# A change to a kernel

A Trainium2 kernel in raw Bass. Each change is traced through the code before it is run; then its result is given, and at the end why.

## The inputs

From the reference program:

~~~python
D_MODEL = 1024
BATCH = 1
SEQ = 256
DEPTH = 1
HEAD_DIM = 64
FOX_HEADS = 4
MLA_HEADS = 6
DIL_HEADS = 6
MLA_Q_RANK = 384
MLA_KV_RANK = 256
MLA_NOPE_DIM = 64
MLA_ROPE_DIM = 32
MLA_QK_DIM = MLA_NOPE_DIM + MLA_ROPE_DIM
MLA_V_DIM = 64
ROT_DIM = HEAD_DIM // 4
ROPE_THETA = 500000.0
DILATED_PATTERNS = ((128, 1), (512, 4), (2048, 16))
Q_BLOCK = 128
FOX_WIDTH = FOX_HEADS * HEAD_DIM
MLA_WIDTH = MLA_HEADS * MLA_V_DIM
DIL_WIDTH = DIL_HEADS * HEAD_DIM
MIX_WIDTH = FOX_WIDTH + MLA_WIDTH + DIL_WIDTH
MEM_TOKENS = 256
MEM_HEADS = 4
MEM_WIDTH = MEM_HEADS * HEAD_DIM
N_EXPERTS = 32
TOP_K = 4
D_EXPERT = 1024
SWIGLU_ALPHA = 1.702
SWIGLU_LIMIT = 7.0
MOE_CHUNK = 512
RMS_EPS = 1e-6
IN_SPLIT_SIZES = (FOX_WIDTH, FOX_WIDTH, FOX_WIDTH, FOX_HEADS,
                  MLA_Q_RANK, MLA_KV_RANK, MLA_ROPE_DIM,
                  DIL_WIDTH, DIL_WIDTH, DIL_WIDTH)
IN_SPLIT_POINTS = tuple(int(v) for v in np.cumsum(IN_SPLIT_SIZES)[:-1])
~~~

The reference program's inputs, by name, type and shape:

~~~text
x: float32 [1, 256, 1024]
mem: float32 [1, 256, 1024]
positions: int32 [1, 256]
g_mix: float32 [1, 1024]
w_in: float32 [1, 1024, 2596]
b_forget: float32 [1, 4]
g_qa: float32 [1, 64]
g_ka: float32 [1, 64]
g_cq: float32 [1, 384]
g_ckv: float32 [1, 256]
w_uq: float32 [1, 384, 576]
w_ukv: float32 [1, 256, 768]
g_qb: float32 [1, 96]
g_kb: float32 [1, 96]
g_qc: float32 [1, 64]
g_kc: float32 [1, 64]
g_group: float32 [1, 1024]
w_out: float32 [1, 1024, 1024]
g_xmem: float32 [1, 1024]
g_mem: float32 [1, 1024]
w_mq: float32 [1, 1024, 256]
w_mkv: float32 [1, 1024, 512]
g_qm: float32 [1, 64]
g_km: float32 [1, 64]
w_mo: float32 [1, 256, 1024]
g_ffn: float32 [1, 1024]
w_router: float32 [1, 1024, 32]
b_router: float32 [1, 32]
w_e1: float32 [1, 32, 1024, 2048]
b_e1: float32 [1, 32, 2048]
w_e2: float32 [1, 32, 1024, 1024]
b_e2: float32 [1, 32, 1024]
~~~

## The kernel

This version passes the check below. Parts that the changes do not touch are left out, as marked.

~~~python
import itertools
import math
import numpy as np
import concourse.bass as bass
from concourse import mybir
F32 = mybir.dt.float32
I32 = mybir.dt.int32
ALU = mybir.AluOpType
ACT = mybir.ActivationFunctionType
AX = mybir.AxisListType
P = 128
D = 1024
T = 256
NT = T // P
KC = D // P
# ... lines 16 to 24 left out
E = 32
F = 1024
SLOTS = 64
MAX_ROUNDS = T // SLOTS
# ... lines 29 to 36 left out
    _at += _w
IN_W = _at
CHUNKS = {"cq": ("cq", "cq", 65536), "ckv": ("ckv", "kr", 77824), "qk": ("qa", "ka", 0), "vf": ("va", "fa", 16384),
          "qc": ("qc", "qc", 24704), "kc": ("kc", "kc", 36992), "vc": ("vc", "vc", 49280)}
CHUNKS = {n: (COL[a][0], COL[b][1], at) for n, (a, b, at) in CHUNKS.items()}
UNIT_NAMES = [f"{k}{h}" for k, n in (("f", FOX_H), ("m", MLA_H), ("d", DIL_H)) for h in range(n)]
# ... lines 43 to 49 stand in the diff
GROUP = 5
PER_STEP = W1_UNITS + W2_UNITS
MORE = (0, 35, 30, 35)
AT_TURN, AT_SCATTER, AT_GATHER, AT_GATHER_TURN, AT_HIDDEN = 1, (3, 5), 4, 6, 1
B_W1, B_W2, B_SCAT, B_GATHER, B_HID = 0, 2, 3, 5, 6
def build(nc, x, mem, positions, g_mix, w_in, b_forget, g_qa, g_ka, g_cq, g_ckv, w_uq, w_ukv,
          g_qb, g_kb, g_qc, g_kc, g_group, w_out, g_xmem, g_mem, w_mq, w_mkv, g_qm, g_km,
          w_mo, g_ffn, w_router, b_router, w_e1, b_e1, w_e2, b_e2, out):
    base = 16512
    def at(name, shape, off, dt=F32):
        return nc.alloc_sbuf_tensor_at(name, shape, dt, offset=base + off)
    ring = [at(f"ring{k}", [P, UNIT], 32768 * a) for k, a in enumerate((0, 1, 3, 4, 2))]
# ... lines 62 to 75 left out
    gmix_row = at("gain_mix_rows", [KC, P], 127136)
    gmix = at("gain_mix", [P, KC], 127072)
    PT2 = at("probs_T_2", [P, 2, 384], 93184)
    foxT = at("fox_T", [P, 2, 2, T], 126560)
    wukv = at("w_ukv_sb", [P, 2, MLA_H * 128], 131072)
    memx = at("mem_sb", [P, NT, D], 131072)
# ... lines 82 to 88 stand in the diff
    KVm = at("mem_kv", [P, NT, 512], 151552)
    memT = at("mem_kT", [P, 2, T], 155648)
    forget = at("forget_sums", [P, 2, T], 157696)
    SQ = at("head_squares", [P, 2, 3, T], 157696)
    qsq = at("mem_q_squares", [P, 2, T], 157696)
    qmT = at("mem_qT", [P, 2, T], 159744)
    omT = at("mem_oT", [P, 2, T], 161792)
    junk_x2 = at("squares_row", [P, D], 157696)
    Z = 163840
    X = at("x_sb", [P, NT, D], Z)
    H = at("h_sb", [P, NT, D], Z + 8192)
    OT = at("heads_T", [P, KC, T], Z + 8192)
    b1T = at("b1_T", [P, E, 16], Z + 16384)
    hot = at("hot_slot", [P, NT, SLOTS], Z + 18432)
# ... lines 103 to 107 left out
    rank_iota = at("rank_iota", [P, SLOTS], Z + 19200)
# ... lines 109 to 115 left out
    ident = at("ident", [P, P], Z + 23744)
# ... lines 117 to 132 left out
    O = Z + 29824
    hT = at("h_T", [P, KC, T], O)
    SCR = at("scratch", [P, 2560], O + 8192)
    Sb, Pb, PTb = (SCR[:, 768 * k:768 * k + 768].rearrange("p (b n) -> p b n", b=2) for k in range(3))
    Pm = at("mem_probs", [P, NT, 4 * T], O + 8192)
    junk_x1 = Pm[:, 1, :]
    rt = at("route", [P, 8, NT, 36], O + 8192)
    gate_twice = at("gate_twice", [P, NT, 3 * E], O + 10496)
    Hs = at("hidden", [P, F], O)
    xgT = at("xg_T", [P, KC // 2, 2, SLOTS], O + 4096)
    xg = at("xg_rows", [P, D // 2], O + 6144)
    glu = at("glu", [P, KC // 2, 2, SLOTS], O + 8192)
# ... lines 145 to 150 stand in the diff
    PS = nc.alloc_psum_tensor("banks", [P, 8, 512], F32)
    sems = {}
    def S(name):
        if name not in sems:
            sems[name] = nc.alloc_semaphore(name)
        return sems[name]
    V, G, A, TE = nc.vector, nc.gpsimd, nc.scalar, nc.tensor
# ... lines 158 to 161 left out
    REQ_NO = {n: k for k, n in enumerate(REQ)}
# ... lines 163 to 208 left out
    def row_cols(q):
        a = P * W1_ROWS * (q // W1_ROWS) + q % W1_ROWS
        return slice(a, a + W1_ROWS * (P - 1) + 1, W1_ROWS)
    def hidden_cols(q, par):
        return slice(2 * q + par, 2 * q + par + W2_ROWS * (P - 1) + 1, W2_ROWS)
    class Banks:
        def __init__(self, first):
            self.first, self.n = first, 0
        def next(self):
            self.n += 1
            return PS[:, self.first + (self.n - 1) % 4, :]
    made, turned_no, left_no = {}, {}, {}
    def bank_of(name):
        return PS[:, 4 + (made[name] - 1) % 4, :]
# ... lines 223 to 227 left out
    def _(pe):
        product, turn = Banks(4), Banks(0)
        held = [None] * 4
        def into(name, release=None):
            bank = product.next()
            made[name] = product.n
            slot = (product.n - 1) % 4
            for sem, count in held[slot] or ():
# ... lines 236 to 239 left out
            held[slot] = release
            return bank
        def turn_blocks(name, blocks, rows=P):
            bank = turn.next()
            turned_no[name] = turn.n
            if turn.n > 4:
                pe.wait_ge(S("turned_out"), turn.n - 4)
            for k, src in enumerate(blocks):
                ins = TE.transpose(bank[0:rows, P * k:P * k + P], src, ident[:])
            ins.then_inc(S("turned"), 1)
        def keep_busy(n):
            pe.wait_ge(S("turned_out"), turn.n - 3)
            for _ in range(n):
                TE.matmul(PS[:, turn.n % 4, 0:P], ident[:], ident[:], start=True, stop=True)
# ... lines 254 to 256 left out
        def multiply(name, lhs, rhs, n):
            bank = into(name)
            for c in range(n):
                l, r = lhs(c), rhs(c)
                ins = TE.matmul(bank[:, 0:r.shape[-1]], l, r, start=(c == 0), stop=(c == n - 1))
# ... lines 262 to 268 left out
        def scores(*names):
            banks = [into("score_" + name) for name in names]
            for a, b, q0, n in ((0, 128, 0, P), (128, 384, P, 2 * P)):
                for name, bank in zip(names, banks):
                    q, k = ATT[U_OF[name]][0:2]
                    ins = TE.matmul(bank[:, a:b], q[:, q0:q0 + P], k[:, 0:n],
# ... lines 275 to 277 left out
            if names[0][0] == "f":
                pe.wait_ge(S("mm_out"), left_no["cum"])
                for a, b, q0, n in ((0, 128, 0, P), (128, 384, P, 2 * P)):
                    for name, bank in zip(names, banks):
                        r = slice(E * U_OF[name], E * U_OF[name] + E)
                        ins = TE.matmul(bank[:, a:b], forget[r, 0, q0:q0 + P], forget[r, 1, 0:n], start=False, stop=a > 0)
# ... lines 284 to 289 left out
        def values(p):
            pe.wait_ge(S("turned_out"), turned_no["p_" + PAIRS[p][1]])
            bank = into(f"values{p}", [("v_left", 2 * p + 2)])
            for a, c, at_, (first_, last_) in ((0, 0, 0, (True, True)), (P, 0, P, (True, False)), (2 * P, 1, P, (False, True))):
                for par, name in enumerate(PAIRS[p]):
                    u = U_OF[name]
                    ins = TE.matmul(bank[64 * par:64 * par + 64, at_:at_ + P], ATT[u][2][c], probs_T(u)[:, a:a + P],
                                    start=first_, stop=last_)
            ins.then_inc(S("mm_done"), 1)
        def group_sums(g):
# ... lines 300 to 302 left out
            for t in range(NT):
                ins = TE.matmul(bank[:, t:t + 1], SQ[:, s, 0, t * P:(t + 1) * P], U[:, 2, 0:1], start=True, stop=True)
# ... lines 305 to 313 left out
        for _ in range(4):
            TE.matmul(PS[:, 3, 0:P], ident[:], ident[:], start=True, stop=True)
        pe.wait_ge(S("g_mix_in"), 16)
        bank = turn.next()
        turned_no["gmix"] = turn.n
        TE.transpose(bank[:, 0:KC], gmix_row[:], ident[0:KC, 0:KC]).then_inc(S("turned"), 1)
        pe.wait_ge(S("x0_in"), 16)
        turn_rows("x", X, 0)
        def latent_q(t, part):
            if part == 0:
                into(f"cq{t}")
            for c in range(4 * part, 4 * part + 4):
                ins = TE.matmul(bank_of(f"cq{t}")[:, 0:Q_RANK], rows(t)(c), win["cq"][:, c, :], start=(c == 0),
# ... lines 327 to 329 left out
        pe.wait_ge(S("turned_out"), turned_no["x01"])
# ... lines 331 to 336 left out
        pe.wait_ge(S("turned_out"), turned_no["x11"])
# ... lines 338 to 341 left out
        bank = turn.next()
        turned_no["gains"] = turn.n
        pe.wait_ge(S("turned_out"), turn.n - 4)
        TE.transpose(bank[:, 0:3 * KC], g_rows[:], ident[0:3 * KC, 0:3 * KC]).then_inc(S("turned"), 1)
# ... lines 346 to 355 left out
        pe.wait_ge(S("turned_out"), turned_no["ckv"])
# ... lines 357 to 371 left out
        def forget_sums():
# ... lines 373 to 375 left out
            TE.matmul(bank[:, 0:P], logs[0], U[:, 0, :], start=True, stop=True)
            TE.matmul(bank[:, P:2 * P], logs[0], U[:, 2, :], start=True, stop=False)
            TE.matmul(bank[:, P:2 * P], logs[1], U[:, 0, :], start=False, stop=True).then_inc(S("mm_done"), 1)
        into("cum")
        pe.wait_ge(S("w_in_qc_in"), 16)
        bank = into("qc0")
        for c in range(KC):
            if c == KC - 1:
                forget_sums()
            ins = TE.matmul(bank[:, 0:384], rows(0)(c), win["qc"][:, c, :], start=(c == 0), stop=(c == KC - 1))
        ins.then_inc(S("mm_done"), 1)
        pe.wait_ge(S("turned_out"), turned_no["fox1"])
# ... lines 388 to 403 left out
        pe.wait_ge(S("turned_out"), turned_no["mla12"])
# ... lines 405 to 420 left out
        pe.wait_ge(S("turned_out"), turned_no["mem01"])
# ... lines 422 to 424 left out
        pe.wait_ge(S("turned_out"), turned_no["mem11"])
# ... lines 426 to 435 left out
        pe.wait_ge(S("turned_out"), turned_no["dil1b"])
# ... lines 437 to 467 left out
        def queries(t):
            bank = into(f"q{t}", [("q_left", t + 1)])
            for j in range(2):
                for c in range(KC):
                    if j == 0 and c % 4 == 0:
                        pe.wait_ge(S("turned_out"), turned_no[f"x1_{t}{c // 4}"])
                    ins = TE.matmul(bank[:, P * j:P * j + P], wmq[:, c, P * j:P * j + P], hT[:, c, t * P:(t + 1) * P],
                                    start=(c == 0), stop=(c == KC - 1))
            ins.then_inc(S("mm_done"), 1)
        def query_sums(t):
            pe.wait_ge(S("q_squared"), t + 1)
            bank = into(f"ss{t}")
            for j in range(2):
                ins = TE.matmul(bank[:, j:4:2], qsq[:, j, t * P:(t + 1) * P], halves, start=True, stop=True)
            ins.then_inc(S("mm_done"), 1)
        def mem_scores(t):
            pe.wait_ge(S("q_left"), t + 1)
            banks = [into(f"s{par}{t}", [("mem_exped", 4 * t + 2 * par + 2)]) for par in range(2)]
            for j in range(2):
                for par in range(2):
                    r = 64 * par
                    ins = TE.matmul(banks[par][:, T * j:T * j + T], qmT[r:r + 64, j, t * P:(t + 1) * P],
# ... lines 490 to 496 left out
        def mem_values(t):
            pe.wait_ge(S("turned_out"), turned_no[f"pm{t}1"])
            bank = into(f"o{t}", [("o_left", t + 1)])
            for j in range(2):
                for c in range(2):
                    for par in range(2):
                        a = 256 + 64 * (2 * j + par)
                        b = 512 * par + 256 * j + P * c
                        ins = TE.matmul(bank[64 * par:64 * par + 64, P * j:P * j + P], KVm[:, c, a:a + 64],
                                        H[:, t, b:b + P], start=(c == 0), stop=(c == 1))
# ... lines 507 to 511 left out
        def route(t):
            bank = turn.next()
            turned_no[f"parts{t}"] = turn.n
            pe.wait_ge(S("turned_out"), turn.n - 4)
            for half in range(2):
                pe.wait_ge(S("turned_out"), turned_no[f"x2_{t}{half}"])
                for k in range(4):
                    c = 4 * half + k
                    ins = TE.matmul(bank[E * k:E * k + E, 0:P], router_w[:, c, :], hT[:, c, t * P:(t + 1) * P],
                                    start=(half == 0), stop=(half == 1))
            ins.then_inc(S("turned"), 1)
        def logits(t):
            bank = into(f"router{t}")
            pe.wait_ge(S("turned_out"), turned_no[f"parts{t}"])
            TE.matmul(bank[:, 0:E], parts[:, t, :], spread[:], start=True, stop=True).then_inc(S("mm_done"), 1)
        merge("d", 0, 0)
        merge("d", 0, 1)
        merge("d", 1, 0)
        turn_x("x1_", "wd", 0)
        merge("d", 1, 1)
        pe.wait_ge(S("w_mq_scaled"), 1)
        queries(0)
        turn_x("x1_", "wd", 1)
# ... lines 535 to 547 stand in the diff
        pe.wait_ge(S("w_mo_in"), 16)
        mem_values(0)
        mem_out(0, 0)
        mem_out(0, 1)
        turn_probs(1)
        turn_x_half("x2_", "mo", 0, 0)
# ... lines 554 to 565 left out
        keep_busy(5)
        bank = into("ranks")
        pe.wait_ge(S("mask_ready"), 1)
        TE.matmul(bank[:, 0:E], U[:, 1, :], mask[:, 0, 0:E], start=True, stop=True)
        TE.matmul(bank[:, E:2 * E], U[:, 2, :], mask[:, 0, 0:E], start=True, stop=False)
        pe.wait_ge(S("mask_ready"), 2)
        TE.matmul(bank[:, E:2 * E], U[:, 1, :], mask[:, 1, 0:E], start=False, stop=True).then_inc(S("mm_done"), 1)
        bank = into("count", [("counted", 1)])
# ... lines 574 to 589 stand in the diff
                                    H[:, t, 512 * h:512 * h + 512], start=(t == 0), stop=(t == NT - 1))
            ins.then_inc(S("gathered"), 1)
        def turn_gathered(i):
            pe.wait_ge(S("xg_out"), i + 1)
            for q in range(KC // 2):
                ins = TE.transpose(PS[:, B_GATHER, P * q:P * q + P], xg[:, row_cols(q)], ident[:])
            ins.then_inc(S("xg_turned"), 1)
        def turn_hot(i):
            pe.wait_ge(S("added"), NT * (i + 1))
            pe.wait_ge(S("hotg_made"), i + 1)
            for t in range(NT):
                ins = TE.transpose(PS[:, B_SCAT, t * P:(t + 1) * P], hotg[:, t, :], ident[:])
            ins.then_inc(S("hot_turned"), 1)
        def scatter(i, t, first=B_SCAT):
            pe.wait_ge(S("hotT_out"), i + 1)
            pe.wait_ge(S("y_out"), i + 1)
            if t and first == B_SCAT:
                pe.wait_ge(S("added"), NT * (i + 1) + t)
            for h in range(2):
                a = SLOTS * h
                ins = TE.matmul(PS[:, first + h, :], hotT[a:a + SLOTS, t * P:(t + 1) * P], Ys[a:a + SLOTS, :],
                                start=True, stop=True)
            ins.then_inc(S("scattered"), 1)
        def give_biases(t):
# ... lines 614 to 619 left out
            for b in range(2):
                r = slice(64 * b, 64 * b + E)
                ins = TE.matmul(PS[:, B_SCAT + b, :], rt_gateT[r, t * P:(t + 1) * P], b2s[r, :], start=True, stop=True)
            ins.then_inc(S("scattered"), 1)
        def multiply_w1(i, units, c):
            u, j = c // W1_ROWS, c % W1_ROWS
            slot, loads, halved = units(u)
            if j == 0:
# ... lines 628 to 634 stand in the diff
            left = xgT[:, c % 4, c // 4, :]
            for b in range(2):
                for h in range(2):
                    ins = TE.matmul(PS[SLOTS * h:SLOTS * h + SLOTS, B_W1 + b, :], left,
# ... lines 639 to 646 stand in the diff
                if c == 0:
                    pe.wait_ge(S(f"landed{slot}"), 16 * loads)
                elif last and (c % 2 == 0 or c == KC - 1):
                    pe.wait_ge(S(f"last_landed{c}"), 16)
                elif c == KC // 2:
                    pe.wait_ge(S(f"rest_landed{slot}"), 16 * halved)
                if c == 0:
                    pe.wait_ge(S("act_ready"), i + 1)
                    if not (isinstance(i, int) and i == 0):
                        pe.wait_ge(S("y_out"), i)
                for h in range(2):
                    ins = TE.matmul(PS[SLOTS * h:SLOTS * h + SLOTS, B_W2, :], actT[:, c % 4, c // 4, :],
                                    ring[slot][:, D * c + 512 * h:D * c + 512 * h + 512],
                                    start=(c == 0), stop=(c == KC - 1))
                if c % 4 == 3:
                    ins.then_inc(S("w2_used"), 1)
        def turn_hidden(i):
            pe.wait_ge(S("hidden_out"), i + 1)
            if not (isinstance(i, int) and i == 0):
                pe.wait_ge(S("lin_summed"), i)
            for par in range(2):
                for q in range(KC // 2):
                    ins = TE.transpose(PS[:, B_HID + par, P * q:P * q + P],
                                       Hs[:, hidden_cols(q, par)], ident[:])
# ... lines 671 to 681 stand in the diff
                    turn_hot(i - 2)
                if c in AT_SCATTER:
                    scatter(i - 2, AT_SCATTER.index(c))
                if c == AT_GATHER and not end:
# ... lines 686 to 705 stand in the diff
            if c == AT_GATHER:
                gather(1)
            if c == AT_GATHER_TURN:
                turn_gathered(1)
        give_biases(0)
        for c in range(KC):
            multiply_w1(1, first(2), c)
            if c == 1:
                pe.wait_ge(S("more_known"), 1)
                turn_hidden(0)
            if c == AT_GATHER:
                gather(2)
            if c == AT_GATHER_TURN:
                turn_gathered(2)
        for k in range(KC // 2):
            multiply_w2(0, first(4), k)
            if k == 0:
                give_biases(1)
            if k == AT_HIDDEN:
                turn_hidden(1)
        groups = pe.value_load(more_groups[0:1, 0:1], min_val=0, max_val=sum(MORE) // GROUP) + (E - 2) // GROUP
        nn = GROUP * groups + 2
        with pe.Fori(0, groups - 1) as g:
# ... lines 729 to 735 stand in the diff
        multiply_w2(nn - 1, last_units, 1, last=True)
        scatter(nn - 2, 1)
        multiply_w2(nn - 1, last_units, 2, last=True)
        turn_hot(nn - 1)
        multiply_w2(nn - 1, last_units, 3, last=True)
# ... lines 741 to 743 left out
    def _(sp):
# ... lines 745 to 758 left out
        sp.wait_ge(S("mm_done"), made["qk1"])
        sp.dma_start(wmkv[:], w_mkv[0].rearrange("(c p) n -> p c n", p=P)).then_inc(S("w_mkv_in"), 16)
        sp.wait_ge(S("mm_done"), made["ukv11"])
        sp.dma_start(memx[:], mem[0].rearrange("(t p) d -> p t d", p=P)).then_inc(S("mem_in"), 16)
        sp.wait_ge(S("mm_done"), made["kc1"])
        sp.dma_start(wout[:], w_out[0].rearrange("(c p) n -> p c n", p=P)).then_inc(S("w_out_in"), 16)
        def load_w1(e, u, slot):
            sp.dma_start(ring[slot][:], w1_v[e, u]).then_inc(S(f"landed{slot}"), 16)
# ... lines 767 to 772 stand in the diff
            a = slice(HALF * half, HALF * half + HALF)
            sp.dma_start(ring[slot][:, a], w2_v[e, :, a]).then_inc(S(f"{('', 'rest_')[half]}landed{slot}"), 16)
        w1_v = w_e1[0].rearrange("e (c p j) n -> e c p (j n)", p=P, j=W1_ROWS)
        w2_v = w_e2[0].rearrange("e (p j) n -> e p (j n)", j=W2_ROWS)
        sp.wait_ge(S("mm_done"), made["vc1"])
        load_w1_half(0, 1, 1, 1)
        sp.wait_ge(S("turned"), turned_no["mem11"])
        sp.dma_start(wmq[:], w_mq[0].rearrange("(c p) n -> p c n", p=P)).then_inc(S("w_mq_in"), 16)
        sp.wait_ge(S("turned"), turned_no["dil1b"])
        sp.dma_start(wmo[:], w_mo[0].rearrange("(c p) n -> p c n", p=P)).then_inc(S("w_mo_in"), 16)
        sp.dma_start(router_w[:], w_router[0].rearrange("(c p) n -> p c n", p=P)).then_inc(S("router_in"), 16)
# ... lines 784 to 801 stand in the diff
        sp.wait_ge(S("rows_gained"), 2 * NT)
        load_w1_half(1, 1, 1, 3)
        def wait_used(g, n):
# ... lines 805 to 823 stand in the diff
                            load_w2_half(i - 1, half, slot)
                    continue
                if n < RING:
                    wait_used(g - 1, n + PER_STEP * GROUP - RING)
# ... lines 828 to 834 stand in the diff
                        else:
                            load_w2_half(w2_e, half, slot)
                elif r < W1_UNITS:
                    load_w1(w1_e, r, slot)
                else:
                    load_w2(w2_e, slot)
        load_group(0, first=True)
        sp.wait_ge(S("more_known"), 1)
        groups = sp.value_load(more_groups[0:1, 0:1], min_val=0, max_val=sum(MORE) // GROUP) + (E - 2) // GROUP
        with sp.Fori(1, groups - 1) as g:
            load_group(g)
        load_group(groups - 1, end=True)
        wait_used(groups - 1, PER_STEP * GROUP - RING)
        for c, b in ((0, 2), (2, 4), (4, 6), (6, 7), (7, 8)):
            a = slice(D * c, D * b)
            sp.dma_start(ring[0][:, a], w2_v[E - 1, :, a]).then_inc(S(f"last_landed{c}" if c else "landed0"), 16)
        for k in range(2 * NT):
            t, a = k // 2, slice(512 * (k % 2), 512 * (k % 2) + 512)
# ... lines 853 to 856 left out
    def _(pool):
# ... lines 858 to 862 left out
        link(G.memset(ident[:], 0.0))
        G.affine_select(out=ident[:], in_=ident[:], pattern=[[-1, P]], compare_op=ALU.not_equal, fill=1.0,
# ... lines 865 to 947 left out
        pool.wait_ge(S("turned_out"), turned_no["gains"])
# ... lines 949 to 955 left out
        G.iota(iota[:], pattern=[[0, 2], [1, SLOTS]], base=0, channel_multiplier=0,
               allow_small_or_imprecise_dtypes=True)
        G.iota(rank_iota[:], pattern=[[1, SLOTS]], base=1, channel_multiplier=0, allow_small_or_imprecise_dtypes=True)
# ... lines 959 to 962 left out
        for t in range(NT):
            for half in range(2):
                a = slice(512 * half, 512 * half + 512)
                pool.wait_ge(S("mm_out"), left_no[f"mo{t}{half}"])
                G.tensor_tensor(H[:, t, a], X[:, t, a], gain0[:, a], ALU.mult).then_inc(S("rows_gained"), 1)
        pool.wait_ge(S("tables_clear"), 1)
        pool.wait_ge(S("tables_made"), 1)
        def hot_for_gather(i):
            pool.wait_ge(S("gathered"), i)
            G.tensor_copy(pick[:, 0, :], slot_of[:, :, bass.ds(i, 1)].rearrange("p t a -> p (t a)"))
            pool.drain()
            for t in range(NT):
                ins = G.tensor_scalar(hot[:, t, :], iota[:, 0:SLOTS], pick[:, 0, t:t + 1], y2[t],
                                      ALU.is_equal, ALU.mult)
            ins.then_inc(S("hot_made"), 1)
        def hot_for_scatter(i, first=False):
            if not first:
# ... lines 980 to 989 left out
        hot_for_scatter(0, first=True)
# ... lines 991 to 998 left out
    def _(act):
        turned = Banks(0)
        squares_n = [0]
        act.dma_start(gmix_row[:], g_mix[0].rearrange("(c p) -> c p", p=P)).then_inc(S("g_mix_in"), 16)
        for k, g in enumerate((g_group, g_xmem, g_ffn)):
# ... lines 1004 to 1006 left out
        def leave(name, out_ap, k, cols, rows=P):
            src = turned.next()
            assert turned.n == turned_no[name]
            act.wait_ge(S("turned"), turned.n)
            A.copy(out_ap, src[0:rows, 0:cols] if k is None else
                   src[0:rows, 0:cols].rearrange("p (a b) -> p a b", a=k)).then_inc(S("turned_out"), 1)
        def square(name, pieces):
# ... lines 1014 to 1017 left out
            for out_ap, in_ap, col in pieces:
                ins = A.activation(out_ap, in_ap, ACT.Square, accum_out=col) if col is not None else \
                    A.activation(out_ap, in_ap, ACT.Square)
            ins.then_inc(S("squared"), 1)
        def turned_rows(name, t):
            for half in range(2):
                leave(f"{name}{t}{half}", hT[:, 4 * half:4 * half + 4, t * P:(t + 1) * P], 4, 512)
        scored = [0]
        def p_leaves(name):
            u = U_OF[name]
            freed = probs_T_freed(u)
            if freed is not None:
                act.wait_ge(S("mm_done"), made[f"values{freed}"])
            leave("p_" + name, probs_T(u), None, 384)
        def values_leave(p):
# ... lines 1033 to 1035 left out
            act.wait_ge(S("mm_done"), made[f"values{p}"])
            A.activation(OT[:, p, :], src_, ACT.Copy, scale=ggroup[:, p:p + 1]).then_inc(S("v_left"), 1)
            if g == "d" and p == first_:
                act.wait_ge(S("mm_done"), made["sums_f"])
            A.activation(SQ[:, "fmd".index(g) % 2, p - first_, :], src_, ACT.Square).then_inc(S("v_left"), 1)
        def exps(name):
# ... lines 1042 to 1044 left out
            for t, (a, b) in enumerate([(0, cols - 256), (cols - 256, cols)]):
                c = 2 * (u % 2) + t
                ins = A.activation(Pb[:, u % 2, a:b], Sb[:, u % 2, a:b], ACT.Exp, bias=rowmax[:, c:c + 1],
                                   accum_out=rowsum[:, 2 * (u % 4) + t:2 * (u % 4) + t + 1])
            ins.then_inc(S("exped"), 1)
        leave("gmix", gmix[:], None, KC)
# ... lines 1051 to 1053 left out
        for _ in range(2 * NT):
            turned.next()
# ... lines 1056 to 1059 left out
        A.activation(rope[:, 5], rope[:, 3], ACT.Sin, scale=0.5)
        A.activation(rope[:, 4], rope[:, 3], ACT.Sin).then_inc(S("sines"), 1)
        src = turned.next()
        act.wait_ge(S("turned"), turned_no["gains"])
        act.wait_ge(S("turned_out"), turned_no["x11"])
        A.copy(ggroup, src[:, 0:KC])
        A.copy(gcol[:].rearrange("p k c -> p (k c)"), src[:, KC:3 * KC]).then_inc(S("turned_out"), 1)
# ... lines 1067 to 1074 left out
        for t in range(NT):
            leave(f"cq{t}", cqT[:, :, t * P:(t + 1) * P], 3, Q_RANK)
        leave("ckv", ckvT[:], 2, 512)
# ... lines 1078 to 1082 left out
        leave("fox0", foxT[:, 0], 2, 512)
        leave("fox1", foxT[:, 1], 2, 512)
        act.wait_ge(S("forget_abs"), 1)
        A.activation(fe, fe, ACT.Exp, scale=-1.0).then_inc(S("forget_exped"), 1)
        act.wait_ge(S("forget_exped"), 1)
        A.activation(fe, fe, ACT.Ln, bias=1.0).then_inc(S("forget_log"), 1)
        act.wait_ge(S("mem_in"), 16)
        square("mem", [(H[:, t, :], memx[:, t, :], cols_of(0, "mem")[:, t:t + 1]) for t in range(NT)])
# ... lines 1091 to 1099 left out
        for w in range(2):
            for pair in range(3):
                leave(f"mla{w}{pair}", mlaT[0:QK, w, 2 * pair:2 * pair + 2, :], 2, 512, QK)
# ... lines 1103 to 1115 left out
        act.wait_ge(S("mm_done"), made["vc1"])
# ... lines 1117 to 1126 left out
        for w in range(2):
            leave(f"dil{w}a", dilT[:, w, 0:2, :], 2, 512)
            leave(f"dil{w}b", dilT[:, w, 2, :], None, 256)
# ... lines 1130 to 1144 left out
        leave("mem_kT", memT[:], 2, 512)
# ... lines 1146 to 1148 left out
        def query_squares(t):
            act.wait_ge(S("q_left"), t + 1)
            A.activation(qsq[:, :, t * P:(t + 1) * P], qmT[:, :, t * P:(t + 1) * P],
                         ACT.Square).then_inc(S("q_squared"), 1)
        def mem_exps(t):
            act.wait_ge(S("probs_scaled"), t + 1)
            for par in range(2):
                for j in range(2):
                    k = 4 * t + 2 * par + j
                    A.activation(Pm[:, t, 512 * par + T * j:512 * par + T * j + T],
                                 bank_of(f"s{par}{t}")[:, T * j:T * j + T], ACT.Exp, bias=q_bias[:, k:k + 1],
                                 scale=q_y[:, k:k + 1], accum_out=q_sum[:, k:k + 1]).then_inc(S("mem_exped"), 1)
        def probs_leave(t):
            for par in range(2):
                leave(f"pm{t}{par}", H[:, t, 512 * par:512 * par + 512], None, 512)
# ... lines 1164 to 1166 left out
        act.wait_ge(S("mm_done"), made["wd01"])
# ... lines 1168 to 1170 left out
        act.wait_ge(S("mm_done"), made["wd11"])
        turned_rows("x1_", 1)
        square_row("x1_1", 1, "wd11", junk_x1)
        def o_leaves(t):
            act.wait_ge(S("mm_done"), made[f"o{t}"])
            A.copy(omT[:, :, t * P:(t + 1) * P],
# ... lines 1177 to 1183 stand in the diff
        probs_leave(1)
        square_row("x2_0", 0, "mo01", junk_x2[:])
        o_leaves(1)
        act.wait_ge(S("mm_done"), made["q1"])
        turned_rows("x2_", 0)
        leave("parts0", parts[:, 0, :], None, P)
        act.wait_ge(S("squared"), squares_n[0])
        for half in range(2):
            act.wait_ge(S("mm_out"), left_no[f"mo1{half}"])
            ins = A.activation(junk_x2[:, 512 * half:512 * half + 512], X[:, 1, 512 * half:512 * half + 512], ACT.Square,
# ... lines 1194 to 1196 left out
            leave(f"x2_1{half}", hT[:, 4 * half:4 * half + 4, P:2 * P], 4, 512)
        leave("parts1", parts[:, 1, :], None, P)
        act.wait_ge(S("logits_ready"), 1)
        for t in range(NT):
            ins = A.activation(rt[:, 4, t, 0:E], rt[:, 0, t, 0:E], ACT.Exp, bias=rt[:, 2, t, 0:1])
        ins.then_inc(S("gates_exped"), 1)
        def gates_leave():
            act.wait_ge(S("gates_turned"), 1)
            A.copy(rt_gateT[0:3 * E, :], PS[0:3 * E, B_HID, 0:T]).then_inc(S("gateT_out"), 1)
        def xg_leaves(i):
            act.wait_ge(S("gathered"), i + 1)
            if not (isinstance(i, int) and i == 0):
                act.wait_ge(S("xg_turned"), i)
            A.copy(xg[:], PS[:, B_GATHER, :]).then_inc(S("xg_out"), 1)
# ... lines 1211 to 1220 stand in the diff
        def gate_leaves(i):
            act.wait_ge(S("glu_ready"), i + 1)
            if not (isinstance(i, int) and i == 0):
                act.wait_ge(S("act_ready"), i)
            A.activation(sig[:], glu[:], ACT.Sigmoid, scale=ALPHA).then_inc(S("sig_ready"), 1)
        def y_leaves(i):
            act.wait_ge(S("w2_used"), W2_HALVES * (i + 1))
            act.wait_ge(S("scattered"), NT * (i + 1))
            A.copy(Ys[:], PS[:, B_W2, :]).then_inc(S("y_out"), 1)
# ... lines 1230 to 1237 stand in the diff
        xgT_leaves(1)
        gate_leaves(0)
        xg_leaves(2)
        hidden_leaves(1)
        xgT_leaves(2)
        nn = act.value_load(more_i[0:1, 0:1], min_val=0, max_val=sum(MORE)) + E
        with act.Fori(2, nn - 1) as i:
# ... lines 1245 to 1247 left out
            xg_leaves(i + 1)
            hidden_leaves(i)
            xgT_leaves(i + 1)
# ... lines 1251 to 1260 left out
    def _(dve):
# ... lines 1262 to 1275 left out
        def take(name):
            bank = product.next()
            assert made[name] == product.n
# ... lines 1279 to 1339 left out
        def score(name):
# ... lines 1341 to 1350 left out
            for t, (a, e) in enumerate([(0, cols - 256), (cols - 256, cols)]):
# ... lines 1352 to 1361 left out
        def values(p):
            product.next()
        def group_roots(g, count):
            a = slice(2 * "fmd".index(g), 2 * "fmd".index(g) + 2)
# ... lines 1366 to 1380 left out
        dve.wait_ge(S("turned_out"), turned_no["gmix"])
        for t in range(NT):
            for half in range(2):
                n = turned_no[f"x{t}{half}"]
                dve.wait_ge(S("turned"), n)
                V.tensor_tensor(hT[:, 4 * half:4 * half + 4, t * P:(t + 1) * P],
                                PS[:, (n - 1) % 4, :].rearrange("p (c n) -> p c n", c=4),
                                gmix[:, 4 * half:4 * half + 4].unsqueeze(2).to_broadcast([P, 4, P]),
                                ALU.mult).then_inc(S("turned_out"), 1)
# ... lines 1390 to 1392 left out
        link(V.tensor_reduce(spread[:], ident[:].rearrange("p (g e) -> p e g", e=E), AX.X, ALU.add))
# ... lines 1394 to 1406 left out
        link(V.scalar_tensor_tensor(out=r, in0=kf, scalar=-c1, in1=ang, op0=ALU.mult, op1=ALU.add))
        link(V.scalar_tensor_tensor(out=r, in0=kf, scalar=-c2, in1=r, op0=ALU.mult, op1=ALU.add))
        link(V.scalar_tensor_tensor(out=r, in0=kf, scalar=-c3, in1=r, op0=ALU.mult, op1=ALU.add))
# ... lines 1410 to 1436 left out
        link(V.scalar_tensor_tensor(out=gk[:], in0=SG["g_km"], scalar=HD ** -0.5, in1=SG["g_qm"],
                                    op0=ALU.mult, op1=ALU.mult))
# ... lines 1439 to 1578 left out
        def query_roots(t):
            a = slice(4 * t, 4 * t + 4)
# ... lines 1581 to 1602 left out
        def mem_peaks(t):
            a = slice(4 * t, 4 * t + 4)
# ... lines 1605 to 1634 left out
        product.next()
# ... lines 1636 to 1642 left out
        product.next()
# ... lines 1644 to 1652 left out
        link(V.scalar_tensor_tensor(out=rank[:, :, 0:E], in0=b[:, 0:2 * E].rearrange("p (t e) -> p t e", t=NT),
                                    scalar=1.0, in1=mask[:, :, 0:E], op0=ALU.add, op1=ALU.mult))
        dve.sem_inc(S("mm_out"), 1)
        dve.wait_ge(S("tables_clear"), 1)
        for t in range(NT):
            ins = V.tensor_scalar(hot[:, t, :], rank_iota[:], rank[:, t, 0:1], y2[t], ALU.is_equal, ALU.mult)
        ins.then_inc(S("hot_made"), 1)
        V.tensor_scalar(slot_of[:, :, 0:E], rank[:, :, 0:E], -1.0, None, ALU.add)
        V.tensor_scalar(rt[:, 2, :, 0:1], top[:, :, 4:5], -1.0, None, ALU.mult).then_inc(S("logits_ready"), 1)
        for r in range(1, MAX_ROUNDS):
            V.tensor_scalar(slot_of[:, :, E * r:E * r + E], rank[:, :, 0:E], -1.0 - SLOTS * r, None, ALU.add)
# ... lines 1664 to 1666 left out
        link(V.reciprocal(rt[:, 2, :, 9], rt[:, 2, :, 8]))
        V.tensor_tensor(gate[:, :, 0:E], ex[:, :, 0:E], rt[:, 2, :, 9:10].to_broadcast([P, NT, E]),
                        ALU.mult).then_inc(S("gate_ready"), 1)
        dve.wait_ge(S("gate_ready"), 1)
        V.tensor_copy(gate_twice[:, :, 0:E], gate[:, :, 0:E])
        V.tensor_copy(gate_twice[:, :, 2 * E:], gate[:, :, 0:E]).then_inc(S("gates_doubled"), 1)
        for r in range(MAX_ROUNDS):
            ins = V.tensor_copy(gate_of[:, :, E * r:E * r + E], gate[:, :, 0:E])
        ins.then_inc(S("tables_made"), 1)
        most = rt[:, 2, 0, 12:20]
        b = take("count")
        V.tensor_reduce(most[:, 0:1], b[:, 0:E], AX.X, ALU.max).then_inc(S("counted"), 1)
        dve.wait_ge(S("counted"), 1)
        for r in range(1, MAX_ROUNDS):
            ins = V.tensor_scalar(most[:, r:r + 1], most[:, 0:1], SLOTS * r + 0.5, float(MORE[r]), ALU.is_gt, ALU.mult)
        link(ins)
        link(V.tensor_tensor(most[:, 4:5], most[:, 1:2], most[:, 2:3], ALU.add))
        link(V.tensor_tensor(most[:, 4:5], most[:, 4:5], most[:, 3:4], ALU.add))
        V.tensor_copy(more_i, most[:, 4:5])
        V.tensor_scalar(more_groups, most[:, 4:5], 1.0 / GROUP, None, ALU.mult).then_inc(S("more_known"), 1)
        def add(i, t, first=B_SCAT):
            dve.wait_ge(S("scattered"), NT * (i + 1) + t + 1)
            V.tensor_tensor(X[:, t, :], X[:, t, :], PS[:, first:first + 2, :].rearrange("p b n -> p (b n)"),
                            ALU.add).then_inc(S("added"), 1)
        def glu_sum(i):
            bias = [b1T[:, bass.ds(i % E, 1), par:16:2].rearrange("p a (h q) -> p (a q) h", h=2).unsqueeze(3)
                    .to_broadcast([P, KC // 2, 2, SLOTS]) for par in range(2)]
            hidden = [PS[:, B_HID + par, :].rearrange("p (q h s) -> p q h s", q=KC // 2, h=2) for par in range(2)]
# ... lines 1695 to 1705 left out
                                   op1=ALU.mult).then_inc(S("glu_lin_ready"), 1)
        def activate(i):
            n = i + 1
            dve.wait_ge(S("sig_ready"), n)
            dve.wait_ge(S("glu_lin_ready"), n)
# ... lines 1711 to 1717 stand in the diff
        nn = dve.value_load(more_i[0:1, 0:1], min_val=0, max_val=sum(MORE)) + E
        with dve.Fori(2, nn) as i:
            glu_sum(i - 1)
            activate(i - 1)
            for t in range(NT):
# ... lines 1723 to 1727 left out
        for t in range(NT):
            dve.wait_ge(S("added"), NT * nn)
            dve.wait_ge(S("scattered"), NT * nn + t + 1)
            first = (B_SCAT, B_W1)[t]
            for half in range(2):
                a = slice(512 * half, 512 * half + 512)
                V.tensor_tensor(X[:, t, a], X[:, t, a], PS[:, first + half, :], ALU.add).then_inc(S("half_done"), 1)
    block.__exit__(None, None, None)
_INS = ["x", "mem", "positions", "g_mix", "w_in", "b_forget", "g_qa", "g_ka", "g_cq", "g_ckv", "w_uq", "w_ukv",
        "g_qb", "g_kb", "g_qc", "g_kc", "g_group", "w_out", "g_xmem", "g_mem", "w_mq", "w_mkv", "g_qm", "g_km",
        "w_mo", "g_ffn", "w_router", "b_router", "w_e1", "b_e1", "w_e2", "b_e2"]
_OUTS = [((1, T, D), "float32")]
def kernel(**inputs):
# ... lines 1741 to 1750 left out
    for i, (shape, dtype) in enumerate(_OUTS):
# ... lines 1752 to 1757 left out
~~~

## The check

Each version is built for the chip and then run in the instruction-level simulator with its race detector on. The run must end, and the outputs must be finite and agree with the reference within bounds. A version can fail by a data race, a semaphore race, a deadlock, NaN or inf, wrong values, a read of memory that it has not written, or a refusal by the build. The simulator fills memory that was never written with NaN and refuses most reads of bytes that still belong to an earlier tile.

## Change 1, to the kernel above

~~~diff
--- before.py
+++ after.py
@@ -43,7 +43,7 @@
 U_OF = {n: u for u, n in enumerate(UNIT_NAMES)}
 W1_ROWS, W2_ROWS = 4, 8
 W1_UNITS, W2_UNITS = KC // W1_ROWS, F // P // W2_ROWS
-W1_HALVES, W2_HALVES = 2 * W1_UNITS, 2 * W2_UNITS
+W2_HALVES = 2 * W2_UNITS
 UNIT = 2 * F * W1_ROWS
 HALF = UNIT // 2
 RING = 5
@@ -82,7 +82,6 @@
     wmq = at("w_mq_sb", [P, KC, 256], 131072)
     wuq = at("w_uq_sb", [P, 3, MLA_H * QK], 139264)
     rtmp = at("rope_tmp", [P, 2, 2, MLA_H, ROPE], 139264)
-    b1s = at("b1_rows", [E, 2 * F], 81920)
     wmo = at("w_mo_sb", [P, 2, D], 139264)
     rope = at("rope_tab", [P, 8, NT, 16], 146176)
     gain0 = at("gains", [P, D], 147456)
@@ -145,6 +144,7 @@
     lin = at("lin", [P, KC // 2, 2, SLOTS], O + 10240)
     sig = at("sig", [P, KC // 2, 2, SLOTS], O + 12288)
     actT = at("act_T", [P, KC // 2, 2, SLOTS], O + 14336)
+    b1s = at("b1_rows", [P, 2 * F // 4], O + 12288)
     Ys = at("y_sb", [P, D // 2], O + 16384)
     b2s = at("b2_sb", [P, D // 2], O + 16384)
     rt_gateT = at("gate_T", [P, T], Z + 24256)
@@ -535,13 +535,6 @@
         query_sums(0)
         mem_scores(0)
         queries(1)
-        pe.wait_ge(S("b1_in"), 16)
-        bank = turn.next()
-        turned_no["b1"] = turn.n
-        pe.wait_ge(S("turned_out"), turn.n - 4)
-        for k in range(16):
-            ins = TE.transpose(bank[:, E * k:E * k + E], b1s[:, k:k + 16 * (P - 1) + 1:16], ident[0:E, 0:E])
-        ins.then_inc(S("turned"), 1)
         turn_probs(0)
         query_sums(1)
         mem_scores(1)
@@ -574,16 +567,33 @@
         assert product.n % 4 in (0, 1), product.n
         TE.matmul(bank[:, 0:E], U[:, 2, :], mask[:, 0, 0:E], start=True, stop=False)
         TE.matmul(bank[:, 0:E], U[:, 2, :], mask[:, 1, 0:E], start=False, stop=True).then_inc(S("mm_done"), 1)
-        keep_busy(4)
+        keep_busy(2)
         def turn_gates():
             pe.wait_ge(S("gates_doubled"), 1)
             for t in range(NT):
                 ins = TE.transpose(PS[0:3 * E, B_HID, P * t:P * t + P], gate_twice[:, t, :], ident[:])
             ins.then_inc(S("gates_turned"), 1)
+        def gather_first():
+            pe.wait_ge(S("hot_made"), 1)
+            made["first_bank"] = 3 if turn.n % 4 == 2 else 2
+            for half, bank, name in ((0, B_GATHER, "first_gathered"), (1, made["first_bank"], "gathered")):
+                for t in range(NT):
+                    for h in range(2):
+                        a = 512 * h + 256 * half
+                        ins = TE.matmul(PS[SLOTS * h:SLOTS * h + SLOTS, bank, 0:256], hot[:, t, :], H[:, t, a:a + 256],
+                                        start=(t == 0), stop=(t == NT - 1))
+                ins.then_inc(S(name), 1)
+        def turn_first():
+            pe.wait_ge(S("xg_out"), 1)
+            for q in range(KC // 2):
+                ins = TE.transpose(PS[:, made["first_bank"] if q // 2 else B_GATHER, P * (q % 2):P * (q % 2) + P],
+                                   xg[:, row_cols(q)], ident[:])
+                if q == 1:
+                    ins.then_inc(S("first_half_turned"), 1)
+            ins.then_inc(S("xg_turned"), 1)
         def gather(i):
             pe.wait_ge(S("hot_made"), i + 1)
-            if not (isinstance(i, int) and i == 0):
-                pe.wait_ge(S("xgT_out"), i)
+            pe.wait_ge(S("xgT_out"), i)
             for t in range(NT):
                 for h in range(2):
                     ins = TE.matmul(PS[SLOTS * h:SLOTS * h + SLOTS, B_GATHER, :], hot[:, t, :],
@@ -628,7 +638,9 @@
                 pe.wait_ge(S(f"landed{slot}"), 16 * loads)
             if j == W1_ROWS // 2:
                 pe.wait_ge(S(f"rest_landed{slot}"), 16 * halved)
-            if c == 0:
+            if isinstance(i, int) and i == 0 and c in (0, 2):
+                pe.wait_ge(S("xgT_half_out" if c == 0 else "xgT_out"), 1)
+            elif c == 0:
                 pe.wait_ge(S("xgT_out"), i + 1)
                 if not (isinstance(i, int) and i == 0):
                     pe.wait_ge(S("hidden_out"), i)
@@ -639,8 +651,7 @@
                                     ring[slot][:, 2 * F * j:2 * F * j + 2 * F]
                                     .rearrange("p (m r) -> p m r", r=16)[:, 64 * b:64 * b + 64, 8 * h:8 * h + 8],
                                     start=(c == 0), stop=(c == KC - 1))
-            if j % 2:
-                ins.then_inc(S("w1_used"), 1)
+            ins.then_inc(S("w1_used"), 1)
         def multiply_w2(i, units, pair, last=False):
             for c in (2 * pair, 2 * pair + 1):
                 slot, loads, halved = units(0)
@@ -671,11 +682,16 @@
             ins.then_inc(S("hidden_turned"), 1)
         def first(n):
             return lambda k: (n + k, 1, 1)
-        def of_group(g, n, halved=2):
-            return lambda k: ((n + k) % RING, 3 * g + ((n + k) // RING + 2), halved)
+        def of_group(g, n, end=False):
+            return lambda k: unit_of(g, (n + k) // RING, (n + k) % RING, end)
+        def unit_of(g, turn_, slot, end):
+            loads = 3 * g + (turn_ + 2)
+            halved = turn_ + 4 if end else 2 + min(turn_, 1)
+            return (slot, loads + 1, halved + 1) if slot == 0 else (slot, loads, halved)
         def step(g, q, end=False):
             i = GROUP * g + (2 + q)
-            w1, w2 = (of_group(g, n, 3 if end else 2) for n in (PER_STEP * q, PER_STEP * q + W1_UNITS))
+            w1, w2 = (of_group(g, n, end) for n in (PER_STEP * q, PER_STEP * q + W1_UNITS))
+            end = end and q == GROUP - 1
             for c in range(KC):
                 multiply_w1(i, w1, c)
                 if c == AT_TURN:
@@ -686,20 +702,17 @@
                     gather(i + 1)
                 if c == AT_GATHER_TURN and not end:
                     turn_gathered(i + 1)
-            if end:
-                turn_hidden(i)
             for k in range(KC // 2):
                 multiply_w2(i - 1, w2, k)
-                if end and k == 1:
+                if k == (0 if end else AT_HIDDEN):
+                    turn_hidden(i)
+                if end and k == 2:
                     turn_hot(i - 1)
-                elif k == AT_HIDDEN:
-                    turn_hidden(i)
         pe.wait_ge(S("turned_out"), turn.n)
         pe.wait_ge(S("mm_out"), len(left_no))
         pe.wait_ge(S("rows_gained"), 2 * NT)
-        gather(0)
-        keep_busy(2)
-        turn_gathered(0)
+        gather_first()
+        turn_first()
         turn_gates()
         for c in range(KC):
             multiply_w1(0, first(0), c)
@@ -729,7 +742,7 @@
             for q in range(GROUP):
                 step(g, q)
         for q in range(GROUP):
-            step(groups - 1, q, end=q == GROUP - 1)
+            step(groups - 1, q, end=True)
         last_units = of_group(groups, 0)
         multiply_w2(nn - 1, last_units, 0, last=True)
         scatter(nn - 2, 0)
@@ -767,6 +780,9 @@
         def load_w1_half(e, u, half, slot):
             a = slice(HALF * half, HALF * half + HALF)
             sp.dma_start(ring[slot][:, a], w1_v[e, u, :, a]).then_inc(S(f"{('', 'rest_')[half]}landed{slot}"), 16)
+        def load_w1_row(e, j):
+            a = slice(2 * F * j, 2 * F * j + 2 * F)
+            sp.dma_start(ring[0][:, a], w1_v[e, 0, :, a]).then_inc(S(f"{('', 'rest_')[j // 2]}landed0"), 16)
         def load_w2(e, slot):
             sp.dma_start(ring[slot][:], w2_v[e]).then_inc(S(f"landed{slot}"), 16)
         def load_w2_half(e, half, slot):
@@ -784,18 +800,18 @@
         sp.wait_ge(S("mm_done"), made["mem_v1"])
         load_w1_half(0, 0, 0, 0)
         sp.wait_ge(S("mm_done"), made["values7"])
-        sp.dma_start(b1s[:], b_e1[0]).then_inc(S("b1_in"), 16)
         for half in range(2):
             load_w1_half(1, 0, half, 2)
-        load_w2_half(0, 0, 4)
+        for half in range(2):
+            load_w2_half(0, half, 4)
         sp.wait_ge(S("mm_done"), made["wd11"])
         load_w1_half(0, 0, 1, 0)
         load_w1_half(0, 1, 0, 1)
-        sp.wait_ge(S("turned"), turned_no["b1"])
-        load_w2_half(0, 1, 4)
         sp.wait_ge(S("turned"), turned_no["pm11"])
         for h in range(2):
             sp.dma_start(b2s[64 * h:64 * h + E, :], b_e2[0, :, 512 * h:512 * h + 512]).then_inc(S("b2_in"), 16)
+        for b in range(4):
+            sp.dma_start(b1s[E * b:E * b + E, :], b_e1[0, :, 512 * b:512 * b + 512]).then_inc(S("b1_in"), 16)
         sp.wait_ge(S("mm_done"), made["mo11"])
         load_w1_half(1, 1, 0, 3)
         sp.wait_ge(S("squared"), REQ_NO["x2_1"] + 1)
@@ -805,19 +821,38 @@
             i = GROUP * g + (2 + n // PER_STEP)
             r = n % PER_STEP
             if r < W1_UNITS:
-                sp.wait_ge(S("w1_used"), W1_HALVES * i + 2 * (r + 1))
+                sp.wait_ge(S("w1_used"), KC * i + W1_ROWS * (r + 1))
             else:
                 sp.wait_ge(S("w2_used"), W2_HALVES * i)
+        def wait_half_used(n, half):
+            i, r = 2 + n // PER_STEP, n % PER_STEP
+            if r < W1_UNITS:
+                sp.wait_ge(S("w1_used"), KC * i + W1_ROWS * r + 2 * (half + 1))
+            else:
+                sp.wait_ge(S("w2_used"), W2_HALVES * (i - 1) + half + 1)
         def load_group(g, first=False, end=False):
             for n in range(PER_STEP * GROUP):
                 i = GROUP * g + (2 + n // PER_STEP)
                 r, slot = n % PER_STEP, n % RING
+                if first and n == 0:
+                    for j in range(W1_ROWS):
+                        sp.wait_ge(S("w1_used"), j + 1)
+                        load_w1_row(i, j)
+                    continue
                 if first and n < RING:
                     for half in range(2):
                         if n < 2 * W1_UNITS:
-                            sp.wait_ge(S("w1_used"), 2 * n + half + 1)
+                            sp.wait_ge(S("w1_used"), W1_ROWS * n + 2 * (half + 1))
                         else:
                             sp.wait_ge(S("w2_used"), half + 1)
+                        if r < W1_UNITS:
+                            load_w1_half(i, r, half, slot)
+                        else:
+                            load_w2_half(i - 1, half, slot)
+                    continue
+                if first and n < 2 * RING:
+                    for half in range(2):
+                        wait_half_used(n - RING, half)
                         if r < W1_UNITS:
                             load_w1_half(i, r, half, slot)
                         else:
@@ -828,7 +863,7 @@
                 else:
                     wait_used(g, n - RING)
                 w1_e, w2_e = (j % E if first else bass.ds(j % E, 1) for j in (i, i - 1))
-                if end and n // PER_STEP == GROUP - 1:
+                if end:
                     for half in range(2):
                         if r < W1_UNITS:
                             load_w1_half(w1_e, r, half, slot)
@@ -1177,7 +1212,6 @@
                    bank_of(f"o{t}")[:, 0:2 * P].rearrange("p (j n) -> p j n", j=2)).then_inc(S("o_left"), 1)
         mem_exps(0)
         query_squares(1)
-        leave("b1", b1T[:].rearrange("p e k -> p k e"), 16, 512)
         probs_leave(0)
         o_leaves(0)
         mem_exps(1)
@@ -1211,10 +1245,10 @@
         def xgT_leaves(i):
             act.wait_ge(S("xg_turned"), i + 1)
             if not (isinstance(i, int) and i == 0):
-                act.wait_ge(S("w1_used"), W1_HALVES * i)
+                act.wait_ge(S("w1_used"), KC * i)
             A.copy(xgT[:].rearrange("p q h s -> p (q h s)"), PS[:, B_GATHER, :]).then_inc(S("xgT_out"), 1)
         def hidden_leaves(i):
-            act.wait_ge(S("w1_used"), W1_HALVES * (i + 1))
+            act.wait_ge(S("w1_used"), KC * (i + 1))
             if not (isinstance(i, int) and i == 0):
                 act.wait_ge(S("hidden_turned"), i)
             A.copy(Hs[:], PS[:, B_W1:B_W1 + 2, :].rearrange("p b n -> p (b n)")).then_inc(S("hidden_out"), 1)
@@ -1230,8 +1264,14 @@
         def hot_leaves(i):
             act.wait_ge(S("hot_turned"), i + 1)
             A.copy(hotT[:], PS[:, B_SCAT, 0:T]).then_inc(S("hotT_out"), 1)
-        xg_leaves(0)
-        xgT_leaves(0)
+        for half, name in enumerate(("first_gathered", "gathered")):
+            act.wait_ge(S(name), 1)
+            ins = A.copy(xg[:, 256 * half:256 * half + 256], PS[:, (B_GATHER, made["first_bank"])[half], 0:256])
+        ins.then_inc(S("xg_out"), 1)
+        for half, name in enumerate(("first_half_turned", "xg_turned")):
+            act.wait_ge(S(name), 1)
+            A.copy(xgT[:, 2 * half:2 * half + 2].rearrange("p q h s -> p (q h s)"),
+                   PS[:, (B_GATHER, made["first_bank"])[half], 0:256]).then_inc(S(("xgT_half_out", "xgT_out")[half]), 1)
         gates_leave()
         xg_leaves(1)
         hidden_leaves(0)
@@ -1711,7 +1751,11 @@
             if not (isinstance(i, int) and i == 0):
                 dve.wait_ge(S("w2_used"), W2_HALVES * i)
             V.tensor_tensor(actT[:], lin[:], sig[:], ALU.mult).then_inc(S("act_ready"), 1)
+        dve.wait_ge(S("b1_in"), 64)
+        V.transpose(b1T[:].rearrange("p e k -> p k e"),
+                    b1s[:].rearrange("p (a k) -> p k a", k=16)).then_inc(S("b1_turned"), 1)
         add(-1, 0)
+        dve.wait_ge(S("b1_turned"), 1)
         glu_sum(0)
         activate(0)
         add(-1, 1)
~~~

### Trace

1. The hunks, in order.
   - `W1_HALVES` goes.
   - `b1s` moves from 81920 to `O + 12288` as `[128, 512]`.
   - PE loses the sixteen b1 transposes, and ACT loses `leave("b1", …)`.
   - `keep_busy` shrinks.
   - `gather_first` and `turn_first` replace `gather(0)` and `turn_gathered(0)`, using bank 5 plus bank 2 or 3 and the semaphores `first_gathered`, `first_half_turned` and `xgT_half_out`.
   - `w1_used` now rises once per `c`.
   - `unit_of` gives new landed counts.
   - The end step moves `turn_hidden` and `turn_hot`.
   - SP loads both halves of slot 4 early, b1 late, slot 0 by rows, and more units by halves.
   - DVE transposes b1 into `b1T`.

2. Space and lifetime of `b1s`. It covers O+12288 to O+14336, exactly `sig`, and lies inside `Pm[:, 1, :]` (O+12288 to O+16384). The DMAs follow `sp.wait_ge(S("turned"), turned_no["pm11"])`, so PE has finished reading the t=1 probabilities. `junk_x1` squares come earlier on ACT than `mem_exps(1)`. `rt` ends at O+10496 and `gate_twice` at O+11264, both below. Could `sig` be written too early? `gate_leaves(0)` needs `glu_ready`, given by `glu_sum(0)`, which follows `dve.wait_ge(S("b1_turned"), 1)`. That closes the overlap.

3. Values of b1. Partition 32b+e holds `b_e1[e, 512b:512b+512]`. The input view is `[P,16,32]`, so block k takes element 16a+k from partition 32b+e and puts it at partition 32b+a, column e. The result is b1[e, 16(32b+a)+k]. The old transposes read `k + 16p`, and p=32b+a gives the same element. Four DMAs raise `b1_in` to 64, and the wait asks for all 64. SBUF to SBUF in 32x32 blocks is VectorE's transpose form in the Trainium skill's Vector page; the skill does not say how the builder takes a 3-D pattern.

4. Removed b1 turn. `turn.next()` disappears on PE together with its ACT `leave`, so `assert turned.n == turned_no[name]` still pairs. Later banks shift by one on both sides, because ACT derives them from the same numbers. The removed wait `turned_no["b1"]` also delayed the second half of slot 4.

5. Slot 4 is `ring4` at 65536; its second half is 81920 to 98304. `PT2` sits at 93184 to 96256. Is it still read when SP writes? The load now follows `mm_done >= made["values7"]`. There are sixteen units, hence pairs 0 to 7, and mm_done counts products in order, so the probability reads of values7 and of every product before it are finished. Chunks cq and ckv end at 87040 and belong to early products. `wout` is consistent with 16384 to 49152, since the pieces of slots 0 and 1 wait for `wd11`. Some allocations are left out, and nothing printed conflicts.

6. `gather_first`. PE has waited for all `turned_out`, `mm_out` and `rows_gained`. Half 0 writes bank 5 columns 0:256 from H columns 512h to 512h+256; half 1 writes bank 2 or 3 from the next 256. `count` is in bank 7 or 4 by the product assertion, so neither bank is live. Each h owns its own quadrants, with t=0 start and t=1 stop, so no group's bits are cleared by the other. ACT copies to xg columns 0:256 and 256:512, which equals the old layout. `gathered` is raised by the second half only, so the pool's overwrite of `hot` is late enough.

7. `turn_first`. After `xg_out >= 1`, q=0,1 go to bank 5 and q=2,3 to `first_bank`, each at columns 0 and 128. ACT reads bank 5 after `first_half_turned` while PE writes another bank, so no PSUM collision arises. The copies fill `xgT[:, 0:2]` and `xgT[:, 2:4]`. `multiply_w1(0)` at c=0,1 uses q=0,1 after `xgT_half_out`; c=2 waits for `xgT_out >= 1`; c=4,5 reuse q=0,1 with h=1. `gather(1)` at c=4 waits for `xgT_out >= 1`, so bank 5 is free. If `first_bank` is 3, `give_biases(0)` comes after that c=2 wait too; bank 2 is next written by `multiply_w2(0)`, later still.

8. `w1_used`. Each step gives 8. `xgT_leaves(1)` waits 8, `hidden_leaves(0)` waits 8, and `wait_used` uses 8i+4(r+1). Slot 0 row j is replaced after j+1 increments. n=1 halves wait 6 and 8; n=2 waits 10 and 12; n=3 waits 14 and 16; n=4 waits `w2_used` 1 and 2. For n=5, `wait_half_used(0, …)` waits 18 and 20, the halves of step 2's first unit. For n=7, n'=2 waits `w2_used` 3 and 4, from w2(1). All match their readers.

9. Landed counts. Initially every slot has 1 and 1. In group 0, slot 0 gains two landed and two rest pieces, reaching 3/3; other slots reach 2/2. Turn 1 by halves gives 4/4 and 3/3; turn 2, loaded whole, gives 5/4 and 4/3. `unit_of` gives exactly these. Does turn 0 of g=1 wait for too little with halved 2? The rest semaphore already stands at 3, and the whole load is covered by landed 5 (slot 0: 6). A middle group, g=3 turn 1, asks 12 for an ordinary slot: 4 after group 0, then 3 each from groups 1 and 2, then 2 in this one, which is 12. The end group adds one rest per turn: 4, 5, 6 ordinary and 5, 6, 7 for slot 0, matching `turn_ + 4` and its increment. `last_units` asks slot 0 for 3·groups+3: 3·groups+2 earlier loads plus the final piece. With `last`, c=4 takes the `last_landed` branch, so its halved value is unused.

10. End step. PE runs w2(nn-2) k=0, then `turn_hidden(nn-1)`, then k=1,2, `turn_hot(nn-2)`, k=3. k=0 needs `act_ready` from step nn-2, which depends on the earlier hidden turn. `turn_hidden` needs `hidden_out`, fed by completed W1, and `lin_summed` from nn-2. `turn_hot` needs `added` 2(nn-1), reached by the adds of nn-3. No printed dependency returns to a later PE instruction; ACT's tail is left out.

11. Weighing. The riskiest access is the early DMA over `PT2`, closed by `made["values7"]`; next is `b1s` over `sig`, closed by `b1_turned`. Residual doubt lies in the 3-D transpose operand and the omitted allocations. The counts, banks and layouts agree, so a pass is forecast.

Verdict before the run: it passes the check (chance of passing: 79 in 100).

### Result

The version passed the check. It also gave the right result on a Trainium2 chip.

## Why change 1 passed

A near version failed with a data race:

~~~text
PsumBankConflict: PSUM bank conflict (core 0): Activation READ(banks) and the earlier DVE READ(banks) both use PSUM bank 5, partitions 0-31, and nothing orders them: the earlier instruction is DVE instruction #374 and engine Activation is only synchronized with DVE instructions through #360.
Prior Instruction I-4125 : DVE TensorCopy wait:S[gathered]>=1 out=[dt.float32@xg_rows_126_set+256:[[512, 128], [1, 256]]] in=[dt.float32@banks_set+2816:[[4096, 128], [1, 256]]]  update:S[xg_rest_out]++1
Current Instruction I-3293 : ACT TensorCopy wait:S[gathered]>=1 out=[dt.float32@xg_rows_126_set:[[512, 128], [1, 256]]] in=[dt.float32@banks_set+2560:[[4096, 128], [1, 256]]]  update:S[xg_out]++1
~~~

From that version to this one (the hunks that bear on the fault; 2 others are left out):

~~~diff
--- before.py
+++ after.py
@@ -574,8 +574,25 @@
                 ins = TE.transpose(PS[0:3 * E, B_HID, P * t:P * t + P], gate_twice[:, t, :], ident[:])
             ins.then_inc(S("gates_turned"), 1)
+        def gather_first():
+            pe.wait_ge(S("hot_made"), 1)
+            made["first_bank"] = 3 if turn.n % 4 == 2 else 2
+            for half, bank, name in ((0, B_GATHER, "first_gathered"), (1, made["first_bank"], "gathered")):
+                for t in range(NT):
+                    for h in range(2):
+                        a = 512 * h + 256 * half
+                        ins = TE.matmul(PS[SLOTS * h:SLOTS * h + SLOTS, bank, 0:256], hot[:, t, :], H[:, t, a:a + 256],
+                                        start=(t == 0), stop=(t == NT - 1))
+                ins.then_inc(S(name), 1)
+        def turn_first():
+            pe.wait_ge(S("xg_out"), 1)
+            for q in range(KC // 2):
+                ins = TE.transpose(PS[:, made["first_bank"] if q // 2 else B_GATHER, P * (q % 2):P * (q % 2) + P],
+                                   xg[:, row_cols(q)], ident[:])
+                if q == 1:
+                    ins.then_inc(S("first_half_turned"), 1)
+            ins.then_inc(S("xg_turned"), 1)
         def gather(i):
             pe.wait_ge(S("hot_made"), i + 1)
-            if not (isinstance(i, int) and i == 0):
-                pe.wait_ge(S("xgT_out"), i)
+            pe.wait_ge(S("xgT_out"), i)
             for t in range(NT):
                 for h in range(2):
@@ -585,10 +602,6 @@
         def turn_gathered(i):
             pe.wait_ge(S("xg_out"), i + 1)
-            if isinstance(i, int) and i == 0:
-                pe.wait_ge(S("xg_rest_out"), 1)
             for q in range(KC // 2):
                 ins = TE.transpose(PS[:, B_GATHER, P * q:P * q + P], xg[:, row_cols(q)], ident[:])
-                if isinstance(i, int) and i == 0 and q == 1:
-                    ins.then_inc(S("first_half_turned"), 1)
             ins.then_inc(S("xg_turned"), 1)
         def turn_hot(i):
@@ -1253,8 +1265,12 @@
             act.wait_ge(S("hot_turned"), i + 1)
             A.copy(hotT[:], PS[:, B_SCAT, 0:T]).then_inc(S("hotT_out"), 1)
-        act.wait_ge(S("gathered"), 1)
-        A.copy(xg[:, 0:256], PS[:, B_GATHER, 0:256]).then_inc(S("xg_out"), 1)
-        act.wait_ge(S("first_half_turned"), 1)
-        A.copy(xgT[:, 0:2].rearrange("p q h s -> p (q h s)"), PS[:, B_GATHER, 0:256]).then_inc(S("xgT_out"), 1)
+        for half, name in enumerate(("first_gathered", "gathered")):
+            act.wait_ge(S(name), 1)
+            ins = A.copy(xg[:, 256 * half:256 * half + 256], PS[:, (B_GATHER, made["first_bank"])[half], 0:256])
+        ins.then_inc(S("xg_out"), 1)
+        for half, name in enumerate(("first_half_turned", "xg_turned")):
+            act.wait_ge(S(name), 1)
+            A.copy(xgT[:, 2 * half:2 * half + 2].rearrange("p q h s -> p (q h s)"),
+                   PS[:, (B_GATHER, made["first_bank"])[half], 0:256]).then_inc(S(("xgT_half_out", "xgT_out")[half]), 1)
         gates_leave()
         xg_leaves(1)
@@ -1698,6 +1714,4 @@
             ins = V.tensor_copy(gate_of[:, :, E * r:E * r + E], gate[:, :, 0:E])
         ins.then_inc(S("tables_made"), 1)
-        dve.wait_ge(S("gathered"), 1)
-        V.tensor_copy(xg[:, 256:512], PS[:, B_GATHER, 256:512]).then_inc(S("xg_rest_out"), 1)
         most = rt[:, 2, 0, 12:20]
         b = take("count")
@@ -1711,7 +1725,4 @@
         V.tensor_copy(more_i, most[:, 4:5])
         V.tensor_scalar(more_groups, most[:, 4:5], 1.0 / GROUP, None, ALU.mult).then_inc(S("more_known"), 1)
-        dve.wait_ge(S("xg_turned"), 1)
-        V.tensor_copy(xgT[:, 2:4].rearrange("p q h s -> p (q h s)"),
-                      PS[:, B_GATHER, 256:512]).then_inc(S("xgT_rest_out"), 1)
         def add(i, t, first=B_SCAT):
             dve.wait_ge(S("scattered"), NT * (i + 1) + t + 1)
~~~

The most fragile place is the split first gather: two halves are gathered, evacuated, turned and copied out in overlap. What keeps it right is one bank per half, `(1, made["first_bank"], "gathered")`, with both evacuations on ACT. PE writes half 1 in bank 2 or 3 while ACT may read half 0 in bank 5. In `turn_first`, q=2,3 likewise go to `first_bank` while ACT reads bank 5 after `first_half_turned`.

In the near version both halves lay in bank 5. ACT copied `PS[:, B_GATHER, 0:256]` and DVE copied `PS[:, B_GATHER, 256:512]`, each waiting only for `gathered` >= 1. The message names that pair: I-3293 reads from element 2560 = 5·512 and I-4125 from 2816, the same bank in different columns, with nothing ordering them.

The deciding rule is in the message and in the Trainium skill's PSUM page: two engines collide per bank and 32-partition quadrant, reads against reads and disjoint columns included.

Two more places of the near version likely break the rule too (the message does not report them). Its q=2,3 transposes write bank 5 while ACT may read it after `first_half_turned`. DVE's `xgT` copy waits only for `xg_turned`, unordered with that ACT copy.

The trace in hindsight. The forecast was right. Step 7 decided it: ACT reads bank 5 "while PE writes another bank". Step 6 checked banks, columns and quadrants but did not ask whether PE's second gather half may overlap ACT's first copy; the separate bank closes that. Step 11 ranked `PT2` and `b1s` as riskiest and left out the bank split, where the near version failed.

The landed counts 3/3, 5/4 and 12, `w1_used` 18 and 20, `added` 2(nn-1) and the byte ranges all hold.

Step 5 guessed the range of `wout`; steps 2 and 10 lean on left-out lines for `glu_ready` and ACT's tail. The pass settles the doubt in step 3: the 3-D `V.transpose` operand builds and gives right values, on the chip too.

To carry over. When a PSUM result is split so that its evacuation overlaps other work, check for each pair of engines that the halves lie in different banks or different 32-partition quadrants, or are ordered by a semaphore; disjoint columns of one bank and quadrant do not separate them, even for two reads.
